# A change to a kernel

A Trainium2 kernel in raw Bass. Each change is traced through the code before it is run; then its result is given, and at the end why.

## The inputs

From the reference program:

~~~python
D_MODEL = 1024
BATCH = 1
SEQ = 128
DEPTH = 2
DEC_BATCH = 1
DEC_SEQ = 512
PAST_LEN = 128
GRID_W = 64
H_A = 6
DA = 32
V_A = 2 * DA
W_B = 256
CONV_W = 3
H_C = 6
NOPE_C = 64
ROPE_C = 32
QK_C = NOPE_C + ROPE_C
V_C = 64
Q_RANK = 192
KV_RANK = 128
IN_COLS = 2 * H_A * 2 * DA + H_A * V_A + 3 * W_B + Q_RANK + KV_RANK + ROPE_C
MIX_W = H_A * V_A + W_B + H_C * V_C
D_FF = 2816
N_EXPERTS = 8
TOP_K = 2
MOE_FF = 1024
N_DENSE = (DEPTH + 1) // 2
N_MOE = DEPTH // 2
ROPE_THETA = 10000.0
Q_BLOCK = 128
EPS = 1e-6
F32 = jnp.float32
kernel_name = 'hybrid_diffattn_shortconv_mla_denoise_step'
~~~

The reference program's inputs, by name, type and shape:

~~~text
x_prompt: float32 [1, 128, 1024]
x_sample: float32 [1, 512, 1024]
cache_diff_k: float32 [1, 2, 128, 6, 2, 32]
cache_diff_v: float32 [1, 2, 128, 6, 64]
cache_mla_ckv: float32 [1, 2, 128, 128]
cache_mla_krope: float32 [1, 2, 128, 32]
c: float32 [1, 1024]
c_ctx: float32 [1024]
w_ada: float32 [2, 1024, 6144]
b_ada: float32 [2, 6144]
norm_mix: float32 [2, 1024]
norm_ffn: float32 [2, 1024]
w_in: float32 [2, 1024, 2272]
qnorm_a: float32 [2, 32]
knorm_a: float32 [2, 32]
lambda_q1: float32 [2, 32]
lambda_k1: float32 [2, 32]
lambda_q2: float32 [2, 32]
lambda_k2: float32 [2, 32]
subln_a: float32 [2, 64]
conv_w: float32 [2, 3, 256]
conv_b: float32 [2, 256]
norm_qa: float32 [2, 192]
w_qb: float32 [2, 192, 576]
norm_kva: float32 [2, 128]
w_kb: float32 [2, 128, 384]
w_vb: float32 [2, 128, 384]
qnorm_c: float32 [2, 96]
knorm_c: float32 [2, 96]
w_out: float32 [2, 1024, 1024]
ffn_w_gate: float32 [1, 1024, 2816]
ffn_w_up: float32 [1, 1024, 2816]
ffn_w_down: float32 [1, 2816, 1024]
router_w: float32 [1, 1024, 8]
moe_w_gate: float32 [1, 8, 1024, 1024]
moe_w_up: float32 [1, 8, 1024, 1024]
moe_w_down: float32 [1, 8, 1024, 1024]
~~~

## The kernel

This version passes the check below. Parts that the changes do not touch are left out, as marked.

~~~python
import math
from contextlib import ExitStack
import numpy as np
import concourse.bass as bass
from concourse import mybir
P = 128
D_MODEL, KC = 1024, 8
CTX, LAT = 128, 512
TOK = CTX + LAT
NT = TOK // P
HALF = TOK // 2
DEPTH = 2
HEADS = 6
DA, VA_W = 32, 64
NOPE, ROPE_W = 64, 32
QK = NOPE + ROPE_W
Q_RANK, KV_RANK = 192, 128
QR = Q_RANK // 2
A_W = HEADS * 2 * DA
W_B = 256
C_W = Q_RANK + KV_RANK + ROPE_W
IN_COLS = 3 * A_W + 3 * W_B + C_W
B_COL = 3 * A_W
C_COL = B_COL + 3 * W_B
D_FF, EXPERTS, MOE_FF = 2816, 8, 1024
GRID_W = 64
EPS = 1e-6
KEYS = 5 * P
KT_TILES = 6
RAW_SLOTS = 4
UNIT = 2048
ADA_COLS = UNIT // KC
ADA_UNITS = 6 * D_MODEL // ADA_COLS
N_ADA = DEPTH * ADA_UNITS
U_CONV, U_QKV, U_LATENT, U_OUT, U_FFN = 0, 3, 11, 12, 16
ROUND = 12
DENSE_ROUNDS = 2
TAIL_FF = D_FF - DENSE_ROUNDS * MOE_FF
TAIL_PAIRS = TAIL_FF // 256
FFN_UNITS = [DENSE_ROUNDS * ROUND + 2 * TAIL_PAIRS + 4, EXPERTS * ROUND]
LAYER_U = [N_ADA, N_ADA + U_FFN + FFN_UNITS[0]]
SMALL_W = HEADS * QK * 2 + 2 * A_W
R_MIX, R_FFN, R_BADA, R_CW, R_CB, R_QA, N_ROWS = 0, 8, 16, 64, 70, 72, 74
G_QA, G_KA, G_SUB, G_KV, G_QC, G_KC, G_W = 0, 32, 64, 128, 256, 352, 448
M_SHIFT1, M_SCALE1, M_GATE1, M_SHIFT2, M_SCALE2, M_GATE2 = 0, 8, 16, 24, 32, 40
NORMS = 31
ITEMS = 2 * HEADS * NT
A_ITEMS = HEADS * NT
SCORES = 3 * HEADS * NT
TURNS = 9 * HEADS
TILE_ORDER = [1, 2, 3, 4, 0]
def products_before(u, parity=None):
    n = 0
    for v in range(N_ADA, u):
        r = v - LAYER_U[v >= LAYER_U[1]]
        if (r < U_QKV or r >= U_OUT) and (parity is None or v % 2 == parity):
            n += 1
    return n
def score_of(j, c):
    return 2 * j + c if j < A_ITEMS else A_ITEMS + j
def comps_of(j):
    return 2 if j < A_ITEMS else 1
def groups_of(h):
    return 6 if h < HEADS else 3
def groups_before(h):
    return 6 * min(h, HEADS) + 3 * max(h - HEADS, 0)
def groups_at(k, place):
    if k < 0 or k % NT > 2 or k // NT + 1 >= 2 * HEADS:
        return None
    h = k // NT + 1
    if groups_of(h) == 6:
        return h, 2 * (k % NT) + place
    return (h, k % NT) if place == 0 else None
class Chain:
    def __init__(self, engine, sem):
        self.engine, self.sem, self.n, self.offset = engine, sem, 0, 0
    def then(self, instruction):
        self.n += 1
        instruction.then_inc(self.sem, 1)
        self.engine.wait_ge(self.sem, self.n + self.offset)
    def begin(self, offset):
        self.start, self.offset = self.n, offset
        return self.n
    def end(self, start, per, trips):
        assert self.n - start == per, (self.n - start, per)
        self.n, self.offset = start + per * trips, 0
def trunk_program(nc, I, O):
    f32, f32r = mybir.dt.float32, mybir.dt.float32r
    ALU, ACT, AX = mybir.AluOpType, mybir.ActivationFunctionType, mybir.AxisListType
    nc_base = (nc.sbuf_base + 31) // 32 * 32
    ctx = ExitStack()
    with ctx:
        def at(name, shape, offset, dt=f32):
            return nc.alloc_sbuf_tensor_at(name, shape, dt, offset=nc_base + offset)
        OFF_X, OFF_RAW, OFF_SPLIT, OFF_H = 0, 20480, 53248, 86016
        OFF_R = OFF_H + 40960
        OFF_QC, OFF_E, OFF_OB = OFF_R + 35328, OFF_R + 46848, OFF_R + 62208
        OFF_U = OFF_R + 67328
        OFF_CN = OFF_U + 3200
        OFF_S = OFF_R + 77568
        xT = at("xT", [P, KC, TOK], OFF_X)
        raw = [at(f"raw{i}", [P, UNIT], OFF_RAW + i * UNIT * 4) for i in range(RAW_SLOTS)]
        split = [at(f"split{i}", [P, 2, UNIT], OFF_SPLIT + i * UNIT * 8, f32r) for i in range(2)]
        H = at("H", [P, 2, KC, TOK], OFF_H, f32r)
        MIX = at("MIX", [P, 2, KC, TOK], OFF_H, f32r)
        VC = at("VC", [P, KT_TILES, A_W], OFF_H)
        PT = [at(f"PT{i}", [P, KEYS], OFF_H + 9216 + 2560 * i) for i in range(2)]
        KCn = at("KCn", [P, KT_TILES, HEADS, QK], OFF_H + 18432)
        OFF_CT = OFF_H + 32256
        CQT = [at(f"CQT{i}", [QR, 2, 2, P], OFF_CT + 3072 * i, f32r) for i in range(2)]
        CKT = [at(f"CKT{i}", [P, 2, P], OFF_CT + 3072 * i + 2048, f32r) for i in range(2)]
        rope_c = at("rope_c", [P, HEADS, ROPE_W], OFF_CT + 6144)
        QA = at("QA", [P, NT, A_W], OFF_R)
        KA = at("KA", [P, KT_TILES, A_W], OFF_R + 7680)
        VA = at("VA", [P, KT_TILES, A_W], OFF_R + 16896)
        rope_a = at("rope_a", [P, A_W], OFF_R + 26112)
        QC = at("QC", [P, NT, HEADS, QK], OFF_QC)
        OC = at("OC", [P, NT, HEADS * QK], OFF_QC)[:, :, 0:A_W]
        WL = at("WL", [P, 2, SMALL_W], OFF_E, f32r)
        E = at("E", [P, 3, 2, KEYS], OFF_E)
        CONV = at("CONV", [P, 2, TOK], OFF_OB)
        UU = at("UU", [P, 2, TOK], OFF_U)
        rstdT = at("rstdT", [P, TOK], OFF_U)
        sqn = at("sqn", [P, HEADS * QK], OFF_U)
        CC = at("CC", [P, KV_RANK + ROPE_W], OFF_U + 2560)
        HM = at("HM", [P, 2, TOK], OFF_U + 5120)
        CN = at("CN", [P, NT, C_W], OFF_CN)
        KS = at("KS", [P, KT_TILES, 2, 4, DA], OFF_U)
        QT = [at(f"QT{s}", [P, 2, TOK], OFF_SPLIT + s * 16384, f32r) for s in range(2)]
        KT = [at(f"KT{s}", [P, 2, KT_TILES * P], OFF_SPLIT + s * 16384 + 5120, f32r) for s in range(2)]
        QS = [at(f"QS{s}", [P, NT, 2, 4, DA], OFF_SPLIT + s * 16384 + 11264) for s in range(2)]
        LT = [at(f"LT{s}", [QK, (NT + KT_TILES) * P], OFF_SPLIT + s * 16384) for s in range(2)]
        ACTB = at("ACTB", [P, 2, KC, TOK], OFF_R, f32r)
        COMB = at("COMB", [P, EXPERTS, TOK], OFF_R + 40960)
        SG = at("SG", [P, 2, TOK], OFF_R + 61440)
        AT = at("AT", [P, 2, TOK], OFF_R + 66560)
        RW = at("RW", [P, KC * EXPERTS], OFF_R + 71680)
        RWS = at("RWS", [P, 2, KC * EXPERTS], OFF_R + 71936, f32r)
        LG = at("LG", [P, NT, EXPERTS], OFF_R + 72448)
        TOP = at("TOP", [P, NT, 8], OFF_R + 72608)
        IDX = at("IDX", [P, NT, 8], OFF_R + 72768, mybir.dt.uint32)
        IDXF = at("IDXF", [P, NT, 8], OFF_R + 72928)
        GT = at("GT", [P, NT, 4], OFF_R + 73088)
        CB = at("CB", [P, 2, NT, EXPERTS], OFF_R + 73184)
        xn = at("xn", [P, NT, D_MODEL], OFF_H)
        VR = at("VR", [P, DEPTH, P], OFF_R)
        CR = at("CR", [2 * KC, P], OFF_R + 1024)
        LB = at("LB", [P, DEPTH, 4, DA], OFF_R + 1536)
        s_off = [OFF_S]
        def small(name, width, dt=f32):
            t = at(name, [P, width], s_off[0], dt)
            s_off[0] += -(-width * 4 // 32) * 32
            return t
        ident, ones = small("ident", P), small("ones", P)
        MOD = small("MOD", DEPTH * 48 * 2)[:, :].rearrange("p (l m v) -> p l m v", l=DEPTH, v=2)
        GS = small("GS", DEPTH * 2 * KC * 2)[:, :].rearrange("p (l n k v) -> p l n k v", l=DEPTH, n=2, v=2)
        VEC = small("VEC", DEPTH * N_ROWS)[:, :].rearrange("p (l r) -> p l r", l=DEPTH)
        ROPE = small("ROPE", 4 * 64)[:, :].rearrange("p (t s d) -> p t s d", t=4, s=2)
        GR = small("GR", DEPTH * G_W)[:, :].rearrange("p (l g) -> p l g", l=DEPTH)
        CSIL = small("CSIL", 2 * KC)[:, :].rearrange("p (v k) -> p k v", v=2)
        CSPLIT = small("CSPLIT", 4 * KC, f32r)[:, :].rearrange("p (k v) -> p k v", k=KC)
        LAM, LTMP = small("LAM", DEPTH), small("LTMP", DEPTH * 2)
        SS, SSC = small("SS", 24), small("SSC", 4)
        RT, RTC = small("RT", 24), small("RTC", 4)
        NT_ = small("NT_", 24)
        NM, SM, RC, CNEG = small("NM", 6), small("SM", 6), small("RC", 6), small("CNEG", 3)
        iota8, eps = small("iota8", 8), small("eps", 1)
        assert nc_base + s_off[0] <= nc.sbuf_usable_end, (nc_base + s_off[0], nc.sbuf_usable_end)
        PS = ctx.enter_context(nc.psum_tensor("PS", [P, 8, 512], f32))
        PSF = PS[:, :, :].rearrange("p b n -> p (b n)")
        names = ("const_ready small_loaded x_loaded x_turned x_stored vec_turned vec_stored silu_c "
                 "silu_hi silu_lo ada_hi ada_out mod_ready lam_in lam_summed lam_exp setup_done "
                 "split_hi split_lo unit_used sq_ready sq_used hm_ready h_hi h_lo "
                 "setA_free setB_free proj_ready proj_free "
                 "nsq_ready nsq_used root_ready x_root eps_ready normed roped cache_loaded stores "
                 "ct_turned ct_hi ct_lo lat_ready lat_q lat_k subln_gained "
                 "stacked turned turn_out scored max_ready exp_ready w_ready pt_ready pt_out o_ready o_stored "
                 "subln_done mix_turned mix_hi mix_lo conv_hi conv_lo act_ready act_hi act_lo "
                 "router_loaded router_hi router_lo logits_ready top_ready top_exp comb_ready comb_turned comb_stored "
                 "y_turned y_storedA y_storedB dve act pool iota_ready").split()
        S = {n: ctx.enter_context(nc.semaphore(n)) for n in names}
        raw_ready = [ctx.enter_context(nc.semaphore(f"raw_ready{i}")) for i in range(RAW_SLOTS)]
        set_free = [S["setA_free"], S["setB_free"]]
        block = ctx.enter_context(nc.Block())
        def raw_count(n):
            extra = sum(32 for l in range(DEPTH)
                        if LAYER_U[l] + U_LATENT <= n
                        and (LAYER_U[l] + U_LATENT - n) % RAW_SLOTS == 0)
            return 16 * (n // RAW_SLOTS + 1) + extra
        def layer_rounds(l):
            return (DENSE_ROUNDS, TAIL_PAIRS) if l == 0 else (EXPERTS, 0)
        V_RANGES = [(0, 0, CTX), (1, CTX, TOK)]
        HALVES = [[(0, 0, CTX), (1, CTX, HALF)], [(1, 0, HALF)]]
        root_at = [l * NORMS + m + 1 for l in range(DEPTH) for m in range(NORMS) if not 2 * NT <= m < 3 * NT]
        def sets(u, r, parity):
            n = products_before(u, parity)
            return n if r is None else r * (ROUND // 2) + n
        @block.sync
        def _(sp):
            def free_slot(n, value=None):
                if n < RAW_SLOTS:
                    return
                sp.wait_ge(S["split_lo"], n - RAW_SLOTS + 1 + (0 if value is None else value))
            def load(n, source, kc, cols, value=None):
                free_slot(n, value)
                dst = raw[n % RAW_SLOTS][:, 0:kc * cols].rearrange("p (k c) -> p k c", k=kc)
                sp.dma_start(dst, source).then_inc(raw_ready[n % RAW_SLOTS], 16)
            def chunks(w):
                return w.rearrange("(k p) n -> p k n", p=P)
# ... lines 210 to 217 left out
                for row, name, n in ((R_MIX, "norm_mix", 8), (R_FFN, "norm_ffn", 8), (R_BADA, "b_ada", 48),
                                     (R_CB, "conv_b", 2)):
                    sp.dma_start(VR[row:row + n, l, :], I[name][l].rearrange("(k p) -> k p", p=P)).then_inc(
                        S["small_loaded"], 16)
                sp.dma_start(VR[R_CW:R_CW + 6, l, :], I["conv_w"][l].rearrange("w (k p) -> (w k) p", p=P)).then_inc(
                    S["small_loaded"], 16)
                sp.dma_start(VR[R_QA:R_QA + 2, l, 0:QR], I["norm_qa"][l].rearrange("(k p) -> k p", p=QR)).then_inc(
                    S["small_loaded"], 16)
            N_COLUMN_LOADS = 2 + 6 * DEPTH
            for l in range(DEPTH):
                w = chunks(I["w_ada"][l])
                for j in range(ADA_UNITS):
                    n = l * ADA_UNITS + j
                    load(n, w[:, :, j * ADA_COLS:(j + 1) * ADA_COLS], KC, ADA_COLS)
            for l in range(DEPTH):
                base = LAYER_U[l]
                w = chunks(I["w_in"][l])
                for j, col in enumerate((B_COL + W_B, B_COL + 2 * W_B, B_COL)):
                    load(base + U_CONV + j, w[:, :, col:col + W_B], KC, W_B)
                for g in range(4):
                    col, width = (g * A_W, A_W) if g < 3 else (C_COL, C_W)
                    for half in range(2):
                        load(base + U_QKV + 2 * g + half, w[:, 4 * half:4 * half + 4, col:col + width], 4, width)
                n = base + U_LATENT
                free_slot(n)
                dst = raw[n % RAW_SLOTS]
                qw = HEADS * QK
                sp.dma_start(dst[0:QR, 0:2 * qw].rearrange("p (k c) -> p k c", k=2),
                             I["w_qb"][l].rearrange("(k p) n -> p k n", p=QR)).then_inc(raw_ready[n % RAW_SLOTS], 16)
                sp.dma_start(dst[:, 2 * qw:2 * qw + A_W], I["w_kb"][l]).then_inc(raw_ready[n % RAW_SLOTS], 16)
                sp.dma_start(dst[:, 2 * qw + A_W:SMALL_W], I["w_vb"][l]).then_inc(raw_ready[n % RAW_SLOTS], 16)
                w = chunks(I["w_out"][l])
                for j in range(4):
# ... lines 251 to 285 left out
        def _(pool):
# ... lines 287 to 296 left out
            for l in range(DEPTH):
                for col, name, n in ((G_QA, "qnorm_a", DA), (G_KA, "knorm_a", DA), (G_SUB, "subln_a", VA_W),
                                     (G_KV, "norm_kva", KV_RANK), (G_QC, "qnorm_c", QK), (G_KC, "knorm_c", QK)):
                    pool.dma_start(GR[:, l, col:col + n], I[name][l:l + 1, :].broadcast_to([P, n])).then_inc(
                        S["lam_in"], 16)
                for i, name in enumerate(("lambda_q1", "lambda_k1", "lambda_q2", "lambda_k2")):
                    pool.dma_start(LB[:, l, i, :], I[name][l:l + 1, :].broadcast_to([P, DA])).then_inc(
                        S["lam_in"], 16)
            pool.dma_start(ROPE[:, :, :, :], I["rope"].rearrange("p (t s d) -> p t s d", t=4, s=2)).then_inc(
                S["lam_in"], 16)
            def gain_rope(l, buf, t, groups, d, col, scratch, rotate):
                x = buf
                gain = GR[:, l, col:col + d].unsqueeze(1).broadcast_to([P, groups, d])
# ... lines 310 to 323 left out
                ch.then(nc.gpsimd.tensor_tensor(tail, tail, cos.unsqueeze(1).broadcast_to([P, groups, ROPE_W]),
                                                ALU.mult))
                nc.gpsimd.tensor_tensor(tail, tail, scratch, ALU.add).then_inc(S["roped"], 1)
            pool.wait_ge(S["setup_done"], 1)
            pool.wait_ge(S["iota_ready"], 8)
            stores = 0
# ... lines 330 to 381 left out
        N_ROW_LOADS = 10 * DEPTH + 1
        def unit_width(l, k):
            if U_QKV <= k < U_LATENT:
                return 4 * (A_W if k < U_QKV + 6 else C_W)
            if l == 0 and k >= U_FFN + DENSE_ROUNDS * ROUND + 2 * TAIL_PAIRS:
                return TAIL_FF // P * 256
            return UNIT
        def mixer_act(A, act, l, base, split_hi, squares, nsq, root):
# ... lines 390 to 438 left out
            def turned_hi(t):
                act.wait_ge(S["ct_turned"], l * KT_TILES + t + 1)
                bank = PS[:, t % 2, :]
                if t < NT:
                    for j in range(2):
                        A.activation(CQT[t % 2][:, 0, j, :], bank[0:QR, j * P:(j + 1) * P], ACT.Identity,
                                     scale=VEC[0:QR, l, R_QA + j:R_QA + j + 1])
                A.copy(CKT[t % 2][:, 0, :], bank[:, 2 * P:3 * P]).then_inc(S["ct_hi"], 1)
            turned_hi(0)
            for t in range(KT_TILES):
# ... lines 449 to 456 left out
                A.copy(KCn[:, t, :, 0:NOPE], PS[:, 4, 0:A_W].rearrange("p (h d) -> p h d", h=HEADS))
                A.copy(VC[:, t, :], PS[:, 5, 0:A_W]).then_inc(S["lat_k"], 1)
                if t < NT:
                    act.wait_ge(S["lat_q"], l * NT + t + 1)
# ... lines 461 to 468 left out
            def turn_out(h, g):
                act.wait_ge(S["turned"], l * TURNS + groups_before(h) + g + 1)
                s = h % 2
                if h < HEADS:
                    dst = (QT[s] if g < 3 else KT[s])[:, :, :].rearrange("p c n -> p (c n)")
                    first, end = 512 * (g % 3), (2 * TOK if g < 3 else 12 * P)
                else:
                    dst, first, end = LT[s], 512 * g, 11 * P
                n = min(512, end - first)
                A.copy(dst[:, first:first + n], PS[0:dst.shape[0], 1, 0:n]).then_inc(S["turn_out"], 1)
            for g in range(6):
                turn_out(0, g)
            for k in range(-2, ITEMS):
                if k + 2 < ITEMS:
                    j = k + 2
                    cols = KEYS if TILE_ORDER[j % NT] else P
                    for c in range(comps_of(j)):
# ... lines 486 to 491 left out
                        else:
                            src = PS[:, bank, 0:P]
                        A.activation(out, src, ACT.Exp, bias=NM[:, m:m + 1], accum_out=SM[:, m:m + 1]).then_inc(
                            S["exp_ready"], 1)
                if (hg := groups_at(k, 0)) is not None:
                    turn_out(*hg)
                if k >= 0:
                    cols = KEYS if TILE_ORDER[k % NT] else P
                    act.wait_ge(S["pt_ready"], l * ITEMS + k + 1)
                    A.copy(PT[k % 2][:, 0:cols], PSF[:, 3072:3072 + cols]).then_inc(S["pt_out"], 1)
                if (hg := groups_at(k, 1)) is not None:
                    turn_out(*hg)
            act.wait_ge(S["o_stored"], (l + 1) * 60)
            split_hi(base + U_OUT)
            A.copy(MIX[:, 0, 3:5, :], CONV[:, :, :]).then_inc(S["conv_hi"], 1)
            for t in range(NT):
                squares(QA[:, t, :], A_W).then_inc(S["nsq_ready"], 1)
# ... lines 509 to 519 left out
            if l == 1:
                act.dma_start(RW[:, :].rearrange("p (k e) -> p k e", e=EXPERTS),
                              I["router_w"][0].rearrange("(k p) e -> p k e", p=P)).then_inc(S["router_loaded"], 16)
                act.wait_ge(S["router_loaded"], 16)
                A.copy(RWS[:, 0, :], RW[:, :]).then_inc(S["router_hi"], 1)
        def ffn_act(A, act, l, base, split_hi):
            rounds, tail = layer_rounds(l)
            acts0 = 0 if l == 0 else 4 * DENSE_ROUNDS + TAIL_PAIRS
            def round_(r, u0, pairs, extra, ahead):
                d_pairs, d_u = extra
                for k in range(2 * pairs + 4):
                    if k < 2 * pairs:
                        j = k // 2
                        if k % 2 == 0:
                            act.wait_ge(S["unit_used"], u0 + k + 1 + d_u)
                            act.wait_ge(set_free[1], sets(u0 + k, r, 1))
                            A.activation(SG[:, :, :].rearrange("p c (h n) -> p (c h) n", h=2), PS[:, 0:4, 0:HALF],
                                         ACT.Silu).then_inc(set_free[0], 1)
                        else:
# ... lines 539 to 542 left out
                            if j == 0:
                                act.wait_ge(S["unit_used"], u0 + d_u)
                            A.copy(ACTB[:, 0, 2 * j:2 * j + 2, :], AT[:, :, :]).then_inc(S["act_hi"], 1)
                    if k + 2 < 2 * pairs + 4 or ahead:
                        split_hi(u0 + k + 2, r)
# ... lines 548 to 556 left out
        def _(act):
            A = nc.scalar
            def split_hi(u, r=None):
                du = 0 if r is None else r * ROUND
                n = u
                act.wait_ge(raw_ready[n % RAW_SLOTS], raw_count(n) + (0 if r is None else r * (ROUND // RAW_SLOTS * 16)))
                if u >= 2:
                    act.wait_ge(S["unit_used"], u - 1 + du)
                k = u - LAYER_U[u >= LAYER_U[1]]
                src = raw[n % RAW_SLOTS]
                if k == U_LATENT:
                    qw = 2 * HEADS * QK
                    A.copy(WL[0:QR, 0, 0:qw], src[0:QR, 0:qw])
                    A.copy(WL[:, 0, qw:SMALL_W], src[:, qw:SMALL_W]).then_inc(S["split_hi"], 1)
                    return
                w = unit_width(int(u >= LAYER_U[1]), k)
                A.copy(split[u % 2][:, 0, 0:w], src[:, 0:w]).then_inc(S["split_hi"], 1)
            act.wait_ge(S["vec_stored"], 1)
            A.activation(CSIL, CSIL, ACT.Silu).then_inc(S["silu_c"], 1)
            act.wait_ge(S["silu_c"], 1)
            A.copy(CSPLIT[:, :, 0:2], CSIL).then_inc(S["silu_hi"], 1)
            act.wait_ge(S["lam_summed"], 1)
            A.activation(LTMP[:, :], LTMP[:, :], ACT.Exp).then_inc(S["lam_exp"], 1)
            for u in range(RAW_SLOTS):
                split_hi(u)
            with act.Fori(0, N_ADA // RAW_SLOTS - 1) as i:
                for s in range(RAW_SLOTS):
                    n = RAW_SLOTS + s
                    act.wait_ge(raw_ready[s], raw_count(n) + i * 16)
                    act.wait_ge(S["unit_used"], n - 1 + i * RAW_SLOTS)
                    A.copy(split[s % 2][:, 0, :], raw[s][:, :]).then_inc(S["split_hi"], 1)
            act.wait_ge(S["setup_done"], 1)
            act.wait_ge(S["eps_ready"], 1)
            split_hi(N_ADA)
            split_hi(N_ADA + 1)
            nsq = [0]
            def squares(src, n, g=None, accum=None):
                if nsq[0]:
                    act.wait_ge(S["nsq_used"], nsq[0])
                ins = A.activation(sqn[:, 0:n] if g is None else sqn[:, 0:n].rearrange("p (g d) -> p g d", g=g), src,
                                   ACT.Square, **({} if accum is None else {"accum_out": accum}))
                return ins
            nroot = [0]
            def root(g, d):
                m = nroot[0] % 2
                act.wait_ge(S["nsq_used"], root_at[nroot[0]])
                sums = SS[:, 12 * m:12 * m + g]
                A.activation(RT[:, 12 * m:12 * m + g], sums, ACT.Sqrt).then_inc(S["root_ready"], 1)
                nroot[0] += 1
            for l in range(DEPTH):
                base = LAYER_U[l]
                for norm in range(2):
# ... lines 609 to 612 left out
                    else:
                        last = base if norm == 0 else base + U_FFN
                        for s in range(2):
                            act.wait_ge(set_free[s], products_before(last, s))
                    for kc in range(KC):
                        if kc >= 2:
# ... lines 619 to 621 left out
                    A.activation(rstdT[:, :].rearrange("p (h n) -> p h n", h=2), PS[:, 0:2, 0:HALF], ACT.Sqrt,
                                 bias=eps[:, :], scale=1.0 / D_MODEL).then_inc(S["x_root"], 1)
                    if q == 0:
                        act.wait_ge(S["mod_ready"], 2)
                    for kc in range(KC):
                        act.wait_ge(S["hm_ready"], q * KC + kc + 1)
# ... lines 628 to 638 left out
            for t in range(NT):
                act.wait_ge(S["y_turned"], 2 * t + 1)
                A.copy(xn[:, t, 0:512], PS[:, 0, :]).then_inc(S["y_storedA"], 1)
        def mixer_dve(V, dve, ch, l, base, split_lo, sums, finish, refine, nsq):
            for g in range(4):
                split_lo(base + U_QKV + 2 * g + 2)
# ... lines 645 to 664 left out
            def turned_lo(t):
                dve.wait_ge(S["ct_hi"], l * KT_TILES + t + 1)
                bank = PS[:, t % 2, :]
                if t < NT:
                    for j in range(2):
                        V.scalar_tensor_tensor(out=CQT[t % 2][:, 1, j, :], in0=bank[0:QR, j * P:(j + 1) * P],
                                               scalar=VEC[0:QR, l, R_QA + j:R_QA + j + 1],
                                               in1=CQT[t % 2][:, 0, j, :].bitcast(f32), op0=ALU.mult, op1=ALU.subtract)
                V.tensor_tensor(CKT[t % 2][:, 1, :], bank[:, 2 * P:3 * P], CKT[t % 2][:, 0, :].bitcast(f32),
                                ALU.subtract).then_inc(S["ct_lo"], 1)
# ... lines 675 to 685 left out
            for k in range(-2, ITEMS + 1):
                if k + 2 < ITEMS:
                    j = k + 2
                    for c in range(comps_of(j)):
# ... lines 690 to 694 left out
                        else:
                            src, ax = PS[:, bank, 0:P], AX.X
                        V.tensor_reduce(NM[:, m:m + 1], src, op=ALU.max, axis=ax, negate=True).then_inc(
                            S["max_ready"], 1)
                if 0 <= k + 1 < ITEMS:
# ... lines 700 to 737 left out
        def router_dve(V, dve, ch):
# ... lines 739 to 756 left out
            ch.then(ins)
            V.tensor_tensor(CB[:, 0, :, :], CB[:, 0, :, :], CB[:, 1, :, :], ALU.add).then_inc(S["comb_ready"], 1)
            flat = COMB[:, :, :].rearrange("p e n -> p (e n)")
            for g in range(10):
                dve.wait_ge(S["comb_turned"], g + 1)
                V.tensor_copy(flat[:, 512 * g:512 * g + 512], PS[:, g % 8, :]).then_inc(S["comb_stored"], 1)
        def ffn_dve(V, dve, ch, l, base, split_lo, gated_add):
            rounds, tail = layer_rounds(l)
            acts0 = 0 if l == 0 else 4 * DENSE_ROUNDS + TAIL_PAIRS
            def round_(r, e, u0, pairs, extra, ahead):
                d_pairs, d_u = extra
                n_units = 2 * pairs + 4
                for k in range(n_units):
                    if k < 2 * pairs:
                        j = k // 2
                        if k % 2:
                            dve.wait_ge(S["unit_used"], u0 + k + 1 + d_u)
                            dve.wait_ge(set_free[0], sets(u0 + k - 1, r, 0) + 1)
                            at_ = AT[:, :, :].rearrange("p c (h n) -> p (c h) n", h=2)
# ... lines 776 to 786 left out
                    else:
                        dve.wait_ge(S["unit_used"], u0 + k + 1 + d_u)
                        gated_add(l, M_GATE2, u0 + k, 2 * (k - 2 * pairs))
                    if k + 2 < n_units or ahead:
# ... lines 791 to 800 left out
        def _(dve):
            V = nc.vector
            ch = Chain(dve, S["dve"])
            def split_lo(u, r=None):
                n = u
                dve.wait_ge(S["split_hi"], u + 1 + (0 if r is None else r * ROUND))
                k = u - LAYER_U[u >= LAYER_U[1]]
                src = raw[n % RAW_SLOTS]
                if k == U_LATENT:
                    qw = 2 * HEADS * QK
                    V.tensor_tensor(WL[0:QR, 1, 0:qw], src[0:QR, 0:qw], WL[0:QR, 0, 0:qw].bitcast(f32), ALU.subtract)
                    V.tensor_tensor(WL[:, 1, qw:SMALL_W], src[:, qw:SMALL_W], WL[:, 0, qw:SMALL_W].bitcast(f32),
                                    ALU.subtract).then_inc(S["split_lo"], 1)
                    return
                w = unit_width(int(u >= LAYER_U[1]), k)
                V.tensor_tensor(split[u % 2][:, 1, 0:w], src[:, 0:w], split[u % 2][:, 0, 0:w].bitcast(f32),
                                ALU.subtract).then_inc(S["split_lo"], 1)
            for i in range(2 * NT):
                t, half = i // 2, i % 2
# ... lines 820 to 824 left out
            V.tensor_copy(CSIL, PS[:, 2, 2 * P:2 * P + 2 * KC].rearrange("p (v k) -> p k v", v=2)).then_inc(
                S["vec_stored"], 1)
            dve.wait_ge(S["lam_in"], 16 * N_ROW_LOADS)
            ch.then(V.tensor_tensor(LB[:, :, 0:4:2, :], LB[:, :, 0:4:2, :], LB[:, :, 1:4:2, :], ALU.mult))
            V.tensor_reduce(LTMP[:, :].rearrange("p (l i) -> p l i", l=DEPTH), LB[:, :, 0:4:2, :], op=ALU.add,
                            axis=AX.X).then_inc(S["lam_summed"], 1)
            for l in range(DEPTH):
                l_init = 0.8 - 0.6 * math.exp(-0.3 * l)
                for col, n, factor in ((G_QA, DA, DA ** -0.5), (G_SUB, VA_W, 1.0 - l_init), (G_QC, QK, QK ** -0.5)):
                    V.tensor_scalar(GR[:, l, col:col + n], GR[:, l, col:col + n], float(factor), None, ALU.mult)
            dve.wait_ge(S["lam_exp"], 1)
            for l in range(DEPTH):
                l_init = 0.8 - 0.6 * math.exp(-0.3 * l)
                ch.then(V.tensor_tensor(LAM[:, l:l + 1], LTMP[:, 2 * l + 1:2 * l + 2], LTMP[:, 2 * l:2 * l + 1],
                                        ALU.subtract))
                ins = V.tensor_scalar(LAM[:, l:l + 1], LAM[:, l:l + 1], float(-l_init), None, ALU.add)
            ins.then_inc(S["setup_done"], 1)
            def modulation_out(l, m, s, j):
                dve.wait_ge(S["unit_used"], j + 1)
                out = MOD[:, l, bass.ds(m, 2), :]
                both = PS[:, 4 + s, 0:8].rearrange("p (m a v) -> p m a v", m=2, a=2)
                bias = VEC[:, l, bass.ds(R_BADA + m, 2)].unsqueeze(2).broadcast_to([P, 2, 2])
                V.tensor_tensor(out, both[:, :, 0, :], bias, ALU.add).then_inc(S["ada_hi"], 1)
                dve.wait_ge(S["ada_hi"], j + 1)
                V.tensor_tensor(out, both[:, :, 1, :], out, ALU.add).then_inc(S["ada_out"], 1)
            dve.wait_ge(S["silu_hi"], 1)
            V.tensor_tensor(CSPLIT[:, :, 2:4], CSIL, CSPLIT[:, :, 0:2].bitcast(f32), ALU.subtract).then_inc(
                S["silu_lo"], 1)
            split_lo(0)
            split_lo(1)
            for l in range(DEPTH):
                last = l == DEPTH - 1
                trips = ADA_UNITS // RAW_SLOTS - last
                with dve.Fori(0, trips) as i:
                    for s in range(RAW_SLOTS):
                        n = l * ADA_UNITS + s + 2
                        dve.wait_ge(S["split_hi"], n + 1 + i * RAW_SLOTS)
                        V.tensor_tensor(split[s % 2][:, 1, :], raw[n % RAW_SLOTS][:, :],
                                        split[s % 2][:, 0, :].bitcast(f32), ALU.subtract).then_inc(S["split_lo"], 1)
                        modulation_out(l, 2 * (i * RAW_SLOTS + s), s, l * ADA_UNITS + s + i * RAW_SLOTS)
                if last:
                    for s in range(RAW_SLOTS):
                        j = ADA_UNITS - RAW_SLOTS + s
                        split_lo(l * ADA_UNITS + j + 2)
                        modulation_out(l, 2 * j, s, l * ADA_UNITS + j)
            dve.wait_ge(S["ada_out"], N_ADA)
            for norm, m in ((0, M_SCALE1), (1, M_SCALE2)):
                ch.then(V.tensor_scalar(GS[:, :, norm, :, :], MOD[:, :, m:m + KC, :], 1.0, None, ALU.add))
                first = (R_MIX, R_FFN)[norm]
                g = VEC[:, :, first:first + KC].unsqueeze(3).broadcast_to([P, DEPTH, KC, 2])
                V.tensor_tensor(GS[:, :, norm, :, :], GS[:, :, norm, :, :], g, ALU.mult).then_inc(S["mod_ready"], 1)
            dve.wait_ge(S["mod_ready"], 2)
            nsq = [0]
            def refine(r, root_, mean, tmp):
                ch.then(V.reciprocal(r, root_))
                ch.then(V.tensor_tensor(tmp, r, r, ALU.mult))
                ch.then(V.scalar_tensor_tensor(out=tmp, in0=tmp, scalar=-0.5, in1=mean, op0=ALU.mult, op1=ALU.mult))
                ch.then(V.scalar_tensor_tensor(out=r, in0=tmp, scalar=1.5, in1=r, op0=ALU.add, op1=ALU.mult))
            nroot = [0, 0]
            def sums(g, d, former=None):
                if former is not None:
                    dve.wait_ge(*former)
                dve.wait_ge(S["nsq_ready"], nsq[0] + 1)
                nsq[0] += 1
                m = nroot[0] % 2
                s_ = SS[:, 12 * m:12 * m + g]
                ch.then(V.tensor_reduce(s_, sqn[:, 0:g * d].rearrange("p (g d) -> p g d", g=g), op=ALU.add, axis=AX.X))
                V.tensor_scalar(s_, s_, 1.0 / d, EPS, ALU.mult, ALU.add).then_inc(S["nsq_used"], 1)
                nroot[0] += 1
            def finish(x):
                g, d = x.shape[1], x.shape[2]
                m = nroot[1] % 2
                nroot[1] += 1
                dve.wait_ge(S["root_ready"], nroot[1])
                r = RT[:, 12 * m:12 * m + g]
                refine(r, r, SS[:, 12 * m:12 * m + g], NT_[:, 12 * m:12 * m + g])
                return V.tensor_tensor(x, x, r.unsqueeze(2).broadcast_to([P, g, d]), ALU.mult)
            def gated_add(l, gate, u, chunks):
                for c in range(2):
                    for hf in range(2):
                        for v, a, b in HALVES[hf]:
                            k = chunks + c
                            x = xT[:, k, hf * HALF + a:hf * HALF + b]
                            ins = V.scalar_tensor_tensor(out=x, in0=PS[:, 4 * (u % 2) + 2 * c + hf, a:b],
                                                         scalar=MOD[:, l, gate + k, v:v + 1], in1=x,
                                                         op0=ALU.mult, op1=ALU.add)
                ins.then_inc(set_free[u % 2], 1)
            for l in range(DEPTH):
                base = LAYER_U[l]
                for norm in range(2):
# ... lines 915 to 939 left out
                    if norm == 0:
                        split_lo(base + 2)
                        dve.wait_ge(S["unit_used"], base + 2)
                        dve.wait_ge(S["setA_free"], products_before(base, 0) + 1)
                        uu = UU[:, :, :].rearrange("p c (h n) -> p (c h) n", h=2)
# ... lines 945 to 947 left out
                        for c in range(2):
# ... lines 949 to 951 left out
                            for a, b, w in ((0, CTX, CTX), (CTX, TOK, GRID_W)):
# ... lines 953 to 956 left out
                                ch.then(V.scalar_tensor_tensor(out=dst[:, :, 0:w - 1], in0=src[:, :, 1:w],
                                                               scalar=tap[2], in1=dst[:, :, 0:w - 1], op0=ALU.mult,
                                                               op1=ALU.add))
                        dve.wait_ge(S["unit_used"], base + 3)
                        cv = CONV[:, :, :].rearrange("p c (h n) -> p (c h) n", h=2)
                        V.tensor_tensor(cv, cv, PS[:, 0:4, 0:HALF], ALU.mult).then_inc(set_free[0], 1)
                        split_lo(base + 4)
                        mixer_dve(V, dve, ch, l, base, split_lo, sums, finish, refine, nsq)
                        for j in range(4):
                            u = base + U_OUT + j
                            dve.wait_ge(S["unit_used"], u + 1)
                            gated_add(l, M_GATE1, u, 2 * j)
                            split_lo(u + 2)
# ... lines 970 to 976 left out
        def mixer_pe(T, pe, l, base, turn, product):
# ... lines 978 to 983 left out
            for g in range(4):
                w_ = A_W if g < 3 else C_W
                for half in range(2):
                    u = base + U_QKV + 2 * g + half
                    pe.wait_ge(S["split_lo"], u + 1)
                    W = split[u % 2][:, :, 0:4 * w_].rearrange("p s (k n) -> p s k n", k=4)
                    for t in range(NT):
# ... lines 991 to 998 left out
                        if half == 1 and t < NT - 1:
                            ins.then_inc(S["proj_ready"], 1)
                    ins.then_inc(S["unit_used"], 1)
            pe.wait_ge(S["proj_free"], (l + 1) * 20)
            def turn_c(t):
                if t >= 2:
                    pe.wait_ge(S["ct_lo"], l * KT_TILES + t - 1)
                if t < NT:
                    pe.wait_ge(S["nsq_used"], l * NORMS + 2 * NT + t + 1)
                    for j in range(2):
                        turn(PS[0:QR, t % 2, j * P:(j + 1) * P], CN[:, t, j * QR:(j + 1) * QR])
                    kv = CN[:, t, Q_RANK:Q_RANK + KV_RANK]
                else:
                    pe.wait_ge(S["cache_loaded"], (l + 1) * 64)
                    kv = CC[:, 0:KV_RANK]
                turn(PS[:, t % 2, 2 * P:3 * P], kv).then_inc(S["ct_turned"], 1)
# ... lines 1015 to 1038 left out
            pe.sem_inc(S["unit_used"], 1)
# ... lines 1040 to 1144 left out
            def round_(r, u0, pairs, kd, d_pairs):
                for k in range(2 * pairs + 4):
                    u = u0 + k
                    free = products_before(u, u % 2)
                    pe.wait_ge(set_free[u % 2], free if r is None else r * (ROUND // 2) + free)
                    if k == 2 * pairs:
                        pe.wait_ge(S["act_lo"], acts0 + pairs + d_pairs)
                    product(u, KC if k < 2 * pairs else kd, H if k < 2 * pairs else ACTB, r)
# ... lines 1153 to 1158 left out
        def _(pe):
            T = nc.tensor
            def turn(out, in_):
                return T.transpose(out, in_, ident[0:in_.shape[0], 0:in_.shape[0]])
            def product(u, k_chunks, A, r=None, cols=256):
                pe.wait_ge(S["split_lo"], u + 1 + (0 if r is None else r * ROUND))
                W = split[u % 2][:, :, 0:k_chunks * cols].rearrange("p s (k n) -> p s k n", k=k_chunks)
                for c in range(2):
                    for k in range(k_chunks):
                        for w, a in ((0, 0), (0, 1), (1, 0)):
                            for hf in range(2):
                                ins = T.matmul(PS[:, 4 * (u % 2) + 2 * c + hf, 0:HALF],
                                               W[:, w, k, c * P:(c + 1) * P], A[:, a, k, hf * HALF:(hf + 1) * HALF],
                                               start=(k == 0 and w == 0 and a == 0),
                                               stop=(k == k_chunks - 1 and w == 1))
                ins.then_inc(S["unit_used"], 1)
            pe.wait_ge(S["const_ready"], 3)
            pe.wait_ge(S["x_loaded"], 16 * NT)
            for i in range(2 * NT):
                if i >= 2:
                    pe.wait_ge(S["x_stored"], i - 1)
                for k in range(4):
                    kc = 4 * (i % 2) + k
                    ins = turn(PS[:, i % 2, k * P:(k + 1) * P], xn[:, i // 2, kc * P:(kc + 1) * P])
                ins.then_inc(S["x_turned"], 1)
            pe.wait_ge(S["small_loaded"], 16 * (2 + 6 * DEPTH))
            for l in range(DEPTH):
                turn(PS[:, 2, l * P:(l + 1) * P], VR[:, l, :])
            turn(PS[:, 2, 2 * P:2 * P + 2 * KC], CR[:, :]).then_inc(S["vec_turned"], 1)
            pe.wait_ge(S["silu_lo"], 1)
            per = ADA_COLS // P
            def modulation(i, first):
                for s in range(RAW_SLOTS):
                    pe.wait_ge(S["split_lo"], s + 1 + i * RAW_SLOTS)
                    if not first:
                        pe.wait_ge(S["ada_out"], s + 1 - RAW_SLOTS + i * RAW_SLOTS)
                    W = split[s % 2][:, :, :].rearrange("p a (k n) -> p a k n", k=KC)
                    for c in range(per):
                        for k in range(KC):
                            for a in range(2):
                                ins = T.matmul(PS[:, 4 + s, 4 * c:4 * c + 4], W[:, a, k, c * P:(c + 1) * P],
                                               CSPLIT[:, k, :], start=(k == 0 and a == 0), stop=(k == KC - 1 and a == 1))
                    ins.then_inc(S["unit_used"], 1)
            modulation(0, True)
            with pe.Fori(1, N_ADA // RAW_SLOTS) as i:
                modulation(i, False)
            pe.wait_ge(S["ada_out"], N_ADA)
            for l in range(DEPTH):
                base = LAYER_U[l]
                for norm in range(2):
                    q = 2 * l + norm
                    for kc in range(KC):
                        pe.wait_ge(S["sq_ready"], q * KC + kc + 1)
                        for hf in range(2):
                            ins = T.matmul(PS[:, hf, 0:HALF], ones[:, :], HM[:, kc % 2, hf * HALF:(hf + 1) * HALF],
                                           start=(kc == 0), stop=(kc == KC - 1))
                        ins.then_inc(S["sq_used"], 1)
                    pe.wait_ge(S["h_lo"], (q + 1) * KC)
                    if norm == 0:
# ... lines 1218 to 1230 left out
_INPUTS = ["x_prompt", "x_sample", "cache_diff_k", "cache_diff_v", "cache_mla_ckv", "cache_mla_krope", "c", "c_ctx",
# ... lines 1232 to 1235 left out
_OUTPUTS = [("y_prompt", (1, CTX, D_MODEL)), ("y_sample", (1, LAT, D_MODEL)),
            ("new_diff_k", (1, DEPTH, CTX, HEADS, 2, DA)), ("new_diff_v", (1, DEPTH, CTX, HEADS, VA_W)),
            ("new_mla_ckv", (1, DEPTH, CTX, KV_RANK)), ("new_mla_krope", (1, DEPTH, CTX, ROPE_W))]
def rope_table():
    n = ROPE_W // 4
    inv = np.power(np.float32(10000.0), -np.arange(n, dtype=np.float32) / np.float32(n)).astype(np.float32)
    t = np.arange(LAT)
    out = np.zeros((LAT, 2, 2, 2, n), np.float32)
    for half, pos in enumerate((t // GRID_W, t % GRID_W)):
        ang = pos.astype(np.float32)[:, None] * inv[None, :]
        out[:, 0, half, 0] = out[:, 0, half, 1] = np.cos(ang)
        out[:, 1, half, 0], out[:, 1, half, 1] = -np.sin(ang), np.sin(ang)
    return np.ascontiguousarray(out.reshape(4, P, 64).transpose(1, 0, 2).reshape(P, 256))
def kernel(**inputs):
# ... lines 1250 to 1253 left out
    for name in _INPUTS:
        a = np.ascontiguousarray(inputs[name])
        arrays["in_" + name] = a
        I[name] = nc.dram_tensor("in_" + name, a.shape, mybir.dt.from_np(a.dtype), kind="ExternalInput").ap()
    table = rope_table()
    arrays["in_rope"] = table
    I["rope"] = nc.dram_tensor("in_rope", table.shape, mybir.dt.float32, kind="ExternalInput").ap()
    for name, shape in _OUTPUTS:
        O[name] = nc.dram_tensor("out_" + name, shape, mybir.dt.float32, kind="ExternalOutput").ap()
# ... lines 1263 to 1266 left out
~~~

## The check

Each version is built for the chip and then run in the instruction-level simulator with its race detector on. The run must end, and the outputs must be finite and agree with the reference within bounds. A version can fail by a data race, a semaphore race, a deadlock, NaN or inf, wrong values, a read of memory that it has not written, or a refusal by the build. The simulator fills memory that was never written with NaN and refuses most reads of bytes that still belong to an earlier tile.

## Change 1, to the kernel above

~~~diff
--- before.py
+++ after.py
@@ -29,8 +29,9 @@
 KT_TILES = 6
 RAW_SLOTS = 4
 UNIT = 2048
-ADA_COLS = UNIT // KC
-ADA_UNITS = 6 * D_MODEL // ADA_COLS
+ADA_COLS = 512
+ADA_BLOCKS = 6 * D_MODEL // ADA_COLS
+ADA_UNITS = 2 * ADA_BLOCKS
 N_ADA = DEPTH * ADA_UNITS
 U_CONV, U_QKV, U_LATENT, U_OUT, U_FFN = 0, 3, 11, 12, 16
 ROUND = 12
@@ -123,6 +124,7 @@
         rstdT = at("rstdT", [P, TOK], OFF_U)
         sqn = at("sqn", [P, HEADS * QK], OFF_U)
         CC = at("CC", [P, KV_RANK + ROPE_W], OFF_U + 2560)
+        ROWS = at("ROWS", [4, 2, ADA_COLS], OFF_U)
         HM = at("HM", [P, 2, TOK], OFF_U + 5120)
         CN = at("CN", [P, NT, C_W], OFF_CN)
         KS = at("KS", [P, KT_TILES, 2, 4, DA], OFF_U)
@@ -159,6 +161,7 @@
         GR = small("GR", DEPTH * G_W)[:, :].rearrange("p (l g) -> p l g", l=DEPTH)
         CSIL = small("CSIL", 2 * KC)[:, :].rearrange("p (v k) -> p k v", v=2)
         CSPLIT = small("CSPLIT", 4 * KC, f32r)[:, :].rearrange("p (k v) -> p k v", k=KC)
+        SEL = small("SEL", 2)[0:4, :]
         LAM, LTMP = small("LAM", DEPTH), small("LTMP", DEPTH * 2)
         SS, SSC = small("SS", 24), small("SSC", 4)
         RT, RTC = small("RT", 24), small("RTC", 4)
@@ -169,7 +172,7 @@
         PS = ctx.enter_context(nc.psum_tensor("PS", [P, 8, 512], f32))
         PSF = PS[:, :, :].rearrange("p b n -> p (b n)")
         names = ("const_ready small_loaded x_loaded x_turned x_stored vec_turned vec_stored silu_c "
-                 "silu_hi silu_lo ada_hi ada_out mod_ready lam_in lam_summed lam_exp setup_done "
+                 "silu_hi silu_lo rows_out mod_turned ada_out mod_ready lam_in lam_summed lam_exp setup_done "
                  "split_hi split_lo unit_used sq_ready sq_used hm_ready h_hi h_lo "
                  "setA_free setB_free proj_ready proj_free "
                  "nsq_ready nsq_used root_ready x_root eps_ready normed roped cache_loaded stores "
@@ -227,8 +230,8 @@
             for l in range(DEPTH):
                 w = chunks(I["w_ada"][l])
                 for j in range(ADA_UNITS):
-                    n = l * ADA_UNITS + j
-                    load(n, w[:, :, j * ADA_COLS:(j + 1) * ADA_COLS], KC, ADA_COLS)
+                    first, col = KC // 2 * (j % 2), j // 2 * ADA_COLS
+                    load(l * ADA_UNITS + j, w[:, first:first + KC // 2, col:col + ADA_COLS], KC // 2, ADA_COLS)
             for l in range(DEPTH):
                 base = LAYER_U[l]
                 w = chunks(I["w_in"][l])
@@ -577,14 +580,23 @@
             A.copy(CSPLIT[:, :, 0:2], CSIL).then_inc(S["silu_hi"], 1)
             act.wait_ge(S["lam_summed"], 1)
             A.activation(LTMP[:, :], LTMP[:, :], ACT.Exp).then_inc(S["lam_exp"], 1)
-            for u in range(RAW_SLOTS):
-                split_hi(u)
+            def rows_out(b, bb):
+                act.wait_ge(S["unit_used"], 2 * b + 2)
+                A.copy(ROWS[:, bb, :], PS[0:4, 4 + bb, :]).then_inc(S["rows_out"], 1)
+            split_hi(0)
+            split_hi(1)
             with act.Fori(0, N_ADA // RAW_SLOTS - 1) as i:
                 for s in range(RAW_SLOTS):
-                    n = RAW_SLOTS + s
-                    act.wait_ge(raw_ready[s], raw_count(n) + i * 16)
+                    n = s + 2
+                    act.wait_ge(raw_ready[n % RAW_SLOTS], raw_count(n) + i * 16)
                     act.wait_ge(S["unit_used"], n - 1 + i * RAW_SLOTS)
-                    A.copy(split[s % 2][:, 0, :], raw[s][:, :]).then_inc(S["split_hi"], 1)
+                    A.copy(split[s % 2][:, 0, :], raw[n % RAW_SLOTS][:, :]).then_inc(S["split_hi"], 1)
+                    if s % 2 == 0:
+                        rows_out(2 * i + s // 2, s // 2)
+            split_hi(N_ADA - 2)
+            rows_out(N_ADA // 2 - 2, 0)
+            split_hi(N_ADA - 1)
+            rows_out(N_ADA // 2 - 1, 1)
             act.wait_ge(S["setup_done"], 1)
             act.wait_ge(S["eps_ready"], 1)
             split_hi(N_ADA)
@@ -839,14 +851,12 @@
                                         ALU.subtract))
                 ins = V.tensor_scalar(LAM[:, l:l + 1], LAM[:, l:l + 1], float(-l_init), None, ALU.add)
             ins.then_inc(S["setup_done"], 1)
-            def modulation_out(l, m, s, j):
-                dve.wait_ge(S["unit_used"], j + 1)
-                out = MOD[:, l, bass.ds(m, 2), :]
-                both = PS[:, 4 + s, 0:8].rearrange("p (m a v) -> p m a v", m=2, a=2)
-                bias = VEC[:, l, bass.ds(R_BADA + m, 2)].unsqueeze(2).broadcast_to([P, 2, 2])
-                V.tensor_tensor(out, both[:, :, 0, :], bias, ALU.add).then_inc(S["ada_hi"], 1)
-                dve.wait_ge(S["ada_hi"], j + 1)
-                V.tensor_tensor(out, both[:, :, 1, :], out, ALU.add).then_inc(S["ada_out"], 1)
+            def modulation_out(l, b, bb):
+                dve.wait_ge(S["mod_turned"], l * ADA_BLOCKS + b + 1)
+                bias = VEC[:, l, bass.ds(R_BADA + 4 * b, 4)].unsqueeze(2).broadcast_to([P, 4, 2])
+                V.tensor_tensor(MOD[:, l, bass.ds(4 * b, 4), :], PS[:, 6 + bb, 0:8].rearrange("p (m v) -> p m v", v=2),
+                                bias, ALU.add).then_inc(S["ada_out"], 1)
+            V.tensor_tensor(SEL[:, :], ident[0:4, 0:2], ident[0:4, 2:4], ALU.add).then_inc(S["silu_lo"], 1)
             dve.wait_ge(S["silu_hi"], 1)
             V.tensor_tensor(CSPLIT[:, :, 2:4], CSIL, CSPLIT[:, :, 0:2].bitcast(f32), ALU.subtract).then_inc(
                 S["silu_lo"], 1)
@@ -854,20 +864,19 @@
             split_lo(1)
             for l in range(DEPTH):
                 last = l == DEPTH - 1
-                trips = ADA_UNITS // RAW_SLOTS - last
-                with dve.Fori(0, trips) as i:
+                with dve.Fori(0, ADA_UNITS // RAW_SLOTS - last) as i:
                     for s in range(RAW_SLOTS):
                         n = l * ADA_UNITS + s + 2
                         dve.wait_ge(S["split_hi"], n + 1 + i * RAW_SLOTS)
                         V.tensor_tensor(split[s % 2][:, 1, :], raw[n % RAW_SLOTS][:, :],
                                         split[s % 2][:, 0, :].bitcast(f32), ALU.subtract).then_inc(S["split_lo"], 1)
-                        modulation_out(l, 2 * (i * RAW_SLOTS + s), s, l * ADA_UNITS + s + i * RAW_SLOTS)
-                if last:
-                    for s in range(RAW_SLOTS):
-                        j = ADA_UNITS - RAW_SLOTS + s
-                        split_lo(l * ADA_UNITS + j + 2)
-                        modulation_out(l, 2 * j, s, l * ADA_UNITS + j)
-            dve.wait_ge(S["ada_out"], N_ADA)
+                        if s % 2 == 0:
+                            modulation_out(l, 2 * i + s // 2, s // 2)
+            split_lo(N_ADA - 2)
+            modulation_out(l, ADA_BLOCKS - 2, 0)
+            split_lo(N_ADA - 1)
+            modulation_out(l, ADA_BLOCKS - 1, 1)
+            dve.wait_ge(S["ada_out"], N_ADA // 2)
             for norm, m in ((0, M_SCALE1), (1, M_SCALE2)):
                 ch.then(V.tensor_scalar(GS[:, :, norm, :, :], MOD[:, :, m:m + KC, :], 1.0, None, ALU.add))
                 first = (R_MIX, R_FFN)[norm]
@@ -1185,24 +1194,30 @@
             for l in range(DEPTH):
                 turn(PS[:, 2, l * P:(l + 1) * P], VR[:, l, :])
             turn(PS[:, 2, 2 * P:2 * P + 2 * KC], CR[:, :]).then_inc(S["vec_turned"], 1)
-            pe.wait_ge(S["silu_lo"], 1)
-            per = ADA_COLS // P
+            pe.wait_ge(S["silu_lo"], 2)
             def modulation(i, first):
                 for s in range(RAW_SLOTS):
+                    bb, half = s // 2, s % 2
                     pe.wait_ge(S["split_lo"], s + 1 + i * RAW_SLOTS)
-                    if not first:
-                        pe.wait_ge(S["ada_out"], s + 1 - RAW_SLOTS + i * RAW_SLOTS)
-                    W = split[s % 2][:, :, :].rearrange("p a (k n) -> p a k n", k=KC)
-                    for c in range(per):
-                        for k in range(KC):
-                            for a in range(2):
-                                ins = T.matmul(PS[:, 4 + s, 4 * c:4 * c + 4], W[:, a, k, c * P:(c + 1) * P],
-                                               CSPLIT[:, k, :], start=(k == 0 and a == 0), stop=(k == KC - 1 and a == 1))
+                    W = split[half][:, :, :].rearrange("p a (k n) -> p a k n", k=KC // 2)
+                    for k in range(KC // 2):
+                        for a in range(2):
+                            ins = T.matmul(PS[0:4, 4 + bb, :], CSPLIT[:, 4 * half + k, :], W[:, a, k, :],
+                                           start=(s % 2 == 0 and k == 0 and a == 0),
+                                           stop=(half == 1 and k == KC // 2 - 1 and a == 1))
                     ins.then_inc(S["unit_used"], 1)
+                    if half:
+                        pe.wait_ge(S["rows_out"], bb + 1 + 2 * i)
+                        if not first:
+                            pe.wait_ge(S["ada_out"], bb - 1 + 2 * i)
+                        for c in range(4):
+                            ins = T.matmul(PS[:, 6 + bb, 2 * c:2 * c + 2], ROWS[:, bb, c * P:(c + 1) * P], SEL[:, :],
+                                           start=True, stop=True)
+                        ins.then_inc(S["mod_turned"], 1)
             modulation(0, True)
             with pe.Fori(1, N_ADA // RAW_SLOTS) as i:
                 modulation(i, False)
-            pe.wait_ge(S["ada_out"], N_ADA)
+            pe.wait_ge(S["ada_out"], N_ADA // 2)
             for l in range(DEPTH):
                 base = LAYER_U[l]
                 for norm in range(2):
~~~

### Trace

1. Hunks in order.
- Constants: ADA_COLS 512, ADA_BLOCKS 12, ADA_UNITS 24, N_ADA 48.
- ROWS [4,2,512] is placed at OFF_U, and SEL is a new small tile of 2 columns on rows 0:4.
- Semaphores: `ada_hi` goes, `rows_out` and `mod_turned` come.
- SP loads: four K chunks by 512 columns per unit.
- ACT: split loop shifted to n = s + 2, with `rows_out` copying banks 4/5 into ROWS.
- DVE: `modulation_out` reads banks 6/7 per block. A SEL add raises `silu_lo`.
- PE: CSPLIT becomes stationary, W moving, into PS[0:4, 4+bb]. Four small fp32 matmuls go into bank 6+bb. Waits on `ada_out` become 24.

2. Do the unit counts move anything later? Before, 6144/256 = 24 units. Now there are 12 blocks × 2 = 24. N_ADA stays 48, so LAYER_U, `raw_count` and every later `unit_used` target are unchanged.

3. Space. From OFF_S = 86016+40960+77568 = 204544, the small tiles sum as follows: ident and ones 1024, MOD 768, GS 256, VEC 608, ROPE 1024, GR 3584, CSIL 64, CSPLIT 128, SEL 32, LAM and LTMP 64, SS/SSC 128, RT/RTC 128, NT_ 96, NM/SM/RC/CNEG 128, iota8 and eps 64. That is 8096, ending at 212640. The Trainium skill's SBUF page gives about 208 KiB usable, which is 212992. This leaves 352 bytes for nc_base, whose value is not printed. The growth is 32 bytes; nothing shown makes it overflow.

4. Does ROWS collide? It covers OFF_U to OFF_U+4096 on partitions 0:4. HM starts at +5120, so the first squares are clear of it. rstdT is written by ACT after the ones-matmuls, which PE issues after `pe.wait_ge(S["ada_out"], N_ADA // 2)`, hence after its last ROWS read. UU follows later still. The CC load sits in left-out lines, but its bytes also overlap UU. xn is at OFF_H, VR/CR/LB at OFF_R.

5. Loads. Unit j takes chunks 4*(j%2) to +4 and columns 512*(j//2). Unit 0: chunks 0:4, columns 0:512. Unit 1: chunks 4:8, same columns. Unit 23: chunks 4:8, columns 5632:6144. Each fills 4*512 = 2048 elements of a raw slot. SP still waits for `split_lo` >= n-3, which follows both reads of the slot.

6. ACT splits. `split_hi(0)` and `split_hi(1)` come first, then 11 trips of four cover n = 2..45. Trip 0: n=2 waits raw_ready[2] at 16, n=4 waits raw_ready[0] at 32. Trip 5, s=0 is unit 22: raw_count(2)+80 = 96 = 16*(22//4+1). Last trip, s=3 is unit 45: raw_ready[1], 32+160 = 192 = 16*12. Split buffer: unit n waits `unit_used` >= n-1, so unit n-2 is consumed. Then `split_hi(46)` and `split_hi(47)` use negative k, and `unit_width` returns UNIT.

7. Could ACT and PE wait for each other? PE after unit 2b+1 waits `rows_out` >= b+1. ACT reaches `rows_out(b)` after splitting unit 2b+2, which needs `unit_used` >= 2b+1 only. Trip 0: split 2, rows 0 at `unit_used` 2; split 3; split 4 at `unit_used` 3; rows 1 at 4. Unit 3 was split before rows 1. End: split 46, rows 22 at 46; split 47, rows 23 at 48. The raw slot of unit 2b+2 needs `split_lo` >= 2b-1, already given. No cycle here.

8. DVE. `split_lo(0)` and `split_lo(1)`; l=0 has 6 trips, n = 2..25, and blocks 0..11. At s=0 it writes lo of 4i+2 then waits `mod_turned` >= 2i+1, needing only units up to 4i+1. At s=2 it has lo of 4i+3 and 4i+4, and waits 2i+2, needing unit 4i+3. l=1 has 5 trips, n = 26..45, blocks 0..9, waits from 13. Tail: lo 46, block 10 at 23; lo 47, block 11 at 24. l is still 1 after the loop. `ada_out` reaches 24, matching both final waits.

9. Buffer reuse. Bank 4+bb: block b+2 starts after PE has waited for `rows_out` >= b+1, so ACT's read is finished. Bank 6+bb: block B = 2i+bb waits `ada_out` >= B-1, which says block B-2 has been read; i=1, bb=0 waits 1. ROWS[bb]: ACT rewrites it for b+2 after `unit_used` >= 2b+6. That increment belongs to a matmul after block b's small matmuls, and the TensorE page states that matmuls start and complete in program order. ACT on 4/5, DVE on 6/7 and PE never share a bank at once: between `unit_used` of the odd unit and `rows_out` PE is held.

10. Accumulation. start is set only for s even, k=0, a=0; unit 2b+1 continues the same bank with no other start in it. Interposed writes go to banks 6/7, and only at the end of a block. In bank 6+bb the four start=True matmuls clear bits but not data, as the PSUM page states, and none accumulates. All eight columns read are written.

11. Values. The stationary CSPLIT[:, 4*half+k, :] gives rows hi0, hi1, lo0, lo1; summing over a adds both halves of W. Chunk index 4*half+k agrees with the load. SEL = ident[0:4,0:2]+ident[0:4,2:4]: rows (1,0),(0,1),(1,0),(0,1). So column v of the result is hi_v + lo_v for feature c*128+m. MOD gets 4b+c, with bias row R_BADA+4b+c. This agrees with the 48-row layout.

12. Operand rules. Output of 4×512 fp32 is exactly one bank; both f32r operands were written by ACT/DVE as f32r. ROWS and SEL are both fp32 on partitions 0:4, K=4. ACT and DVE may read PSUM.

13. Is ident ready when DVE builds SEL? DVE has already consumed `x_turned`, signalled by PE after `const_ready` >= 3; the lines of that wait are partly left out, but `vec_turned` data it copies depends on the same. PE waits `silu_lo` >= 2, both increments being DVE's, so neither can stand for the other: only both make 2.

14. The removed `ada_hi` wait ordered two MOD writes; now there is one. GS reads MOD after `ada_out` 24. VEC was stored by DVE well before, and PE's mod chain passed through `vec_stored` via ACT's silu.

15. Forecast: no fault found. The riskiest access is ACT's rewrite of ROWS[bb] while small matmuls of block b could read it. `act.wait_ge(S["unit_used"], 2 * b + 2)` closes it with in-order matmuls. Residual doubt is the unprinted nc_base and the left-out CC load. A pass is expected.

Verdict before the run: it passes the check (chance of passing: 88 in 100).

### Result

The version deadlocked.

~~~text
DeadlockException: Deadlock detected!
simulate(): machine quiescent with 54 timeline(s) still parked — deadlock:
  core 0 I-1172: parked on SemWait { wait: SyncWait { sync_type: semaphore, id: 120, ant_name: Some("unit_used"), wait_mode: sem_ge_imm, wait_value: Some(49), wait_reg: None }, receive_overhead_ns: 8 }
  core 0 I-255: parked on SemWait { wait: SyncWait { sync_type: semaphore, id: 119, ant_name: Some("split_lo"), wait_mode: sem_ge_imm, wait_value: Some(49), wait_reg: None }, receive_overhead_ns: 0 }
  core 0 I-3410: parked on SemWait { wait: SyncWait { sync_type: semaphore, id: 118, ant_name: Some("split_hi"), wait_mode: sem_ge_imm, wait_value: Some(51), wait_reg: None }, receive_overhead_ns: 7 }
  core 0 I-550: parked on SemWait { wait: SyncWait { sync_type: semaphore, id: 135, ant_name: Some("normed"), wait_mode: sem_ge_imm, wait_value: Some(1), wait_reg: None }, receive_overhead_ns: 35 }
[cut]
~~~

## Trying a fix

The list is cut and names no engine, but the targets fit the code. `split_hi` at 51 is the DVE in `split_lo(50)`, called as `split_lo(base + 2)`. `unit_used` at 49 fits ACT in `mixer_act`, ahead of `split_hi(50)`. `split_lo` at 49 fits PE's product of unit 48, or SP's load of unit 52. The old DVE tail ran `split_lo(l * ADA_UNITS + j + 2)` for j = 20..23, units 46 to 49. The new tail ends at `split_lo(N_ADA - 1)`, unit 47, so `split_lo` stops at 48. ACT still splits 48 and 49. PE cannot consume unit 48, ACT cannot split 50, and DVE waits for that. The repair must restore DVE's low parts of 48 and 49 before the layer code. Placed after the last `modulation_out`, they hold back no modulation block.

~~~diff
--- before.py
+++ after.py
@@ -877,4 +877,6 @@
             split_lo(N_ADA - 1)
             modulation_out(l, ADA_BLOCKS - 1, 1)
+            split_lo(N_ADA)
+            split_lo(N_ADA + 1)
             dve.wait_ge(S["ada_out"], N_ADA // 2)
             for norm, m in ((0, M_SCALE1), (1, M_SCALE2)):
~~~

`split_lo` now reaches 50 before DVE enters the layer loop, so PE gets its 49 and the circle opens. The new waits, `split_hi` at 49 and 50, need `unit_used` at 47 and 48, which PE raises without these splits. Their raw loads need `split_lo` at 45 and 46, already given. No space or later target changes. The remaining risk is a fault past the stall, such as a race on ROWS' shared bytes or a wrong value; it looks small. Chance of passing: 90 in 100.

The patched version passed the check.

The run confirms that the two low halves were all that was missing; the message's hold-up is gone and no second fault shows. It does not test the patch on a chip. The patch cures the fault and keeps the whole change. DVE now starts unit 48's low half only after the last modulation block, where the old tail interleaved it. `split_lo(N_ADA)` before the last `modulation_out` would likely also serve; no run tested that.

## Why change 1 failed

The rule that decides the case is in the code: a wait for at least a count passes only once that many increments have arrived, and an engine's program order holds back every increment placed after a wait. If the wait needs one of those, directly or through other engines, it never ends. Before the change, DVE's tail ran two units past the modulation, as ACT's calls do, which protected the handover. On a chip the same counts would hang (not run); the Trainium skill's page on debugging hangs lists unsatisfiable semaphore waits as a cause.

The trace in hindsight. Step 8 stopped short: its counts are right, but it took the tail as complete. It recorded "Tail: lo 46, block 10 at 23; lo 47, block 11 at 24" and checked only `mod_turned` and `ada_out`. It never compared unit 47 with the unit at which the old tail had ended. Running the removed loop by hand gives `24 + 20 + 2` to `24 + 23 + 2`.

The printed survivors would also have shown the gap: ACT keeps `split_hi(N_ADA)` and `split_hi(N_ADA + 1)`, while DVE's next printed call is `split_lo(base + 2)`.

Step 2 was right that the later targets are unchanged, but it did not count whether the increments still reach them. Step 7 looked only at ACT and PE and stopped at unit 47, before the handover to the conv units, so it could not meet this cycle. Step 15's forecast of a pass was false: it named a race on ROWS as the main risk and did not ask whether DVE still produced units 48 and 49. The space sum of step 3 recounts correctly.

To carry over. When a rewritten pipeline loop replaces a tail that ran ahead of the consumer, list the unit numbers the removed tail produced and check that each engine's last old unit and first following call still meet without a gap.
